# A change to a kernel

A Trainium2 kernel in raw Bass. Each change is traced through the code before it is run; then its result is given, and at the end why.

## The inputs

From the reference program:

~~~python
D_MODEL = 1024
BATCH = 1
SEQ = 256
DEPTH = 2
HEAD_DIM = 128
N_MEM_TOK = 256
MEM_HEADS = 4
MEM_W = MEM_HEADS * HEAD_DIM
A_GROUPS = ((128, 1), (512, 4), (2048, 16))
N_A_GROUPS = len(A_GROUPS)
A_HEADS = 8
A_W = A_HEADS * HEAD_DIM
B_Q_HEADS = 8
B_KV_HEADS = 2
B_GROUP = B_Q_HEADS // B_KV_HEADS
B_W = B_Q_HEADS * HEAD_DIM
B_KV_W = B_KV_HEADS * HEAD_DIM
MIX_W = A_W
BRANCH_W = MIX_W + MEM_W
IN_A = 3 * N_A_GROUPS * A_W + MEM_W + BRANCH_W
IN_B = B_W + 2 * B_KV_W + MEM_W + BRANCH_W
ROPE_THETA = 500000.0
ROT_DIM_A = HEAD_DIM // 4
AXIAL_THETA = 10000.0
GRID_W = 64
Q_BLOCK = 128
EPS = 1e-6
N_A = (DEPTH + 1) // 2
N_B = DEPTH // 2
HEAD_DIM_2 = 64
ROPE_THETA_2 = 10000.0
A_KV_HEADS = 2
A_WINDOW = 128
B_HEADS = 4
IDX_HEADS = 4
IDX_DIM = 64
IDX_TOPK_MAX = 256
IDX_W_SCALE = (IDX_HEADS * IDX_DIM) ** -0.5
C_HEADS = 4
C_NOPE = 64
C_ROPE = 32
C_V = 64
C_Q_RANK = 256
C_KV_RANK = 128
A_Q = A_HEADS * HEAD_DIM_2
A_KV = A_KV_HEADS * HEAD_DIM_2
B_KV = HEAD_DIM_2
def setup_inputs(seed=0):
    out = dict(first_inputs(seed))
    for name, value in second_inputs(seed + 1).items():
        if name != "x":
            out[name + "_2"] = value
    return out
def setup_inputs(seed=0):
    import zlib
    import numpy as np
    out = dict(_drawn_inputs(seed))
    spreads = {}
    factors = {'norm_g': 3.528,
     'mem_norm_g': 8.0,
     'mem_qn_g': 8.0,
     'mem_kn_g': 7.062,
     'qn_a': 8.0,
     'kn_a': 8.0,
     'qn_b': 8.0,
     'kn_b': 8.0,
     'attn_sinks_2': 22.945,
     'c_q_norm_g_2': 8.0,
     'c_kv_norm_g_2': 8.0}
    for name, (base, spread) in spreads.items():
        noise = np.random.default_rng([zlib.crc32(name.encode()), seed]).standard_normal(out[name].shape)
        drawn = base * np.exp(spread * noise) if base else spread * noise
        out[name] = __import__('jax').numpy.asarray(drawn.astype(out[name].dtype))
    for name, factor in factors.items():
        out[name] = (out[name] * factor).astype(out[name].dtype)
    return out
~~~

## The kernel

This version passes the check below. Parts that the changes do not touch are left out, as marked.

~~~python
TOK, D, P = 256, 1024, 128
BIG = 1e30
MARK = -3e38
def constants():
    import numpy as np
    f = np.float32
    parts, cols, at = ([], []), {}, [0, 0]
    def put(name, a, n=0):
        a = np.ascontiguousarray(a, dtype=f).reshape(P, -1)
        cols[name] = (at[n], at[n] + a.shape[1])
        at[n] += a.shape[1]
        parts[n].append(a)
# ... lines 13 to 18 left out
    at[1] = keep = at[0]
# ... lines 20 to 31 left out
    def angles(pos, dim, theta, second):
        e = np.arange(0, dim, 2, dtype=f) / f(dim)
        inv = f(1.0) / f(theta) ** e if second else f(theta) ** (-e)
# ... lines 35 to 54 left out
    def wait_ge(self, *points):
        for point in points:
            if point is not None and self.passed.get(id(point[0]), 0) < point[1]:
                self.passed[id(point[0])] = point[1]
                self.e.wait_ge(*point)
# ... lines 60 to 82 left out
class Bank:
    def __init__(self, t):
        self.t, self.free = t, None
def program(nc, t, out, cols, keep):
# ... lines 87 to 92 left out
    AX = mybir.AxisListType.X
# ... lines 94 to 111 left out
    const = sb("const", P, max(b for _, b in cols.values()))
# ... lines 113 to 119 left out
    X = sb("X", P, 2, D)
# ... lines 121 to 150 left out
    maskR = sb("maskR", P, 2, TOK, dt=F32R)
    identR = sb("identR", P, P, dt=F32R)
# ... lines 153 to 261 left out
    for n in OUT_ORDER_1:
        slab(f"o1{n}", 1024, by_rows(t["w_out"][1], 4 * n))
# ... lines 264 to 282 left out
    for h, (_, srcs) in enumerate(halves):
# ... lines 284 to 302 left out
    first_normed, first_turned, second_normed = sem("first_normed"), sem("first_turned"), sem("second_normed")
    d_mem, d_ln, d_u, d_late = [sem(f"d_mem{i}") for i in range(2)], sem("d_ln"), sem("d_u"), sem("d_late")
    own = {n: sem(f"{n}_did") for n in ("pe", "act", "dve", "pool", "sp")}
    way_sems = {(w, l, n): sem(f"{w}{l}_{n}_did") for w in ("all", "few") for l in range(2) for n in ("pe", "act", "dve")}
    banks = [Bank(ctx.enter_context(nc.psum_tensor(f"bank{i}", [P, 512], F32))) for i in range(8)]
    done, bank_of, counted = {}, BankOf(banks[0]), []
    def at(*event):
        return done[event] if counted else done.get(event)
    def landed(q):
        return w_landed[ring_of[q // 2]], 16 * ring_count[q // 2]
    def write(pe, act, dve, pool, sp, branch):
        for b in banks:
            b.free = None
        turn = {"proj": 0, "att": 0}
# ... lines 317 to 342 left out
        def dve_cut(until):
            while dve.cut < min(until, 2 * len(halves)):
                q = dve.cut
                dve.cut += 1
                dve.wait_ge((w_high, q + 1))
                hi, lo = quarter_parts(q)
                dve.e.tensor_tensor(lo, quarter_in_ring(q), hi.bitcast(F32), SUB).then_inc(w_low, 1)
        def slab_of(q):
            return next(n for n in slab_at if start(n) <= q < end(n))
        def pe_step():
            q = pe.q
            pe.q += 1
            name = slab_of(q)
            pe.wait_ge((w_low, q + 1))
            (pe_out_step if name[0] in "op" else pe_proj_step)(name, q - start(name), quarter_parts(q), q)
        def act_step():
            q = act.q
            act.q += 1
            act_cut(q + NQ - 1)
            if q + 1 in at_end and at_end[q + 1] in proj:
                act_proj_out(at_end[q + 1])
        def dve_step():
            dve.q += 1
            dve_cut(dve.q + NQ - 2)
        def move(lane, step):
            def ahead(n):
                while n and lane.q < lane.stop:
                    step()
                    n -= 1
            def to(name):
                while lane.q < end(name):
                    step()
            def upto(name, n=None):
                lane.stop = end(name) if n is None else start(name) + n
            return ahead, to, upto
        pe_ahead, pe_to, pe_upto = move(pe, pe_step)
        act_ahead, act_to, act_upto = move(act, act_step)
        dve_ahead, dve_to, dve_upto = move(dve, dve_step)
        def mm3(o, a, b, first, last):
            pe.e.matmul(o, a[0], b[0], start=first, stop=False)
            pe.e.matmul(o, a[0], b[1], start=False, stop=False)
            return pe.e.matmul(o, a[1], b[0], start=False, stop=last)
        def pe_idle(n, b):
# ... lines 386 to 391 stand in the diff
        def pe_proj_step(name, x, w, q):
            lhs, ready, _, _ = proj[name]
            width = slab_w[name]
            if x == 0:
                turn["proj"] ^= 2
                for i in range(2):
                    bank_of["proj", name, i] = banks[turn["proj"] + i]
            for i in range(2):
                b = bank_of["proj", name, i]
                if x == 0:
                    pe.wait_ge(b.free)
                    b.free = at("kept", name, i)
                for k in range(2):
                    kk = 2 * x + k
                    pe.wait_ge(ready(kk, i))
                    mm = mm3(b.t[:, 0:width], [z[:, kk, i * P:(i + 1) * P] for z in lhs], [z[:, k, :] for z in w], kk == 0, kk == 7)
                if i == 1:
                    mm.then_inc(w_used, 1)
                elif x == 3:
                    mm.then_inc(*pe.did("proj", name, 0))
            if x == 3:
                done["proj", name, 1] = (w_used, q + 1)
        def pe_proj_by_tiles(name, meanwhile):
            lhs, ready, _, _ = proj[name]
            width, q = slab_w[name], pe.q
            assert q == start(name)
            pe.q += 4
            turn["proj"] ^= 2
            for i in range(2):
                b = bank_of["proj", name, i] = banks[turn["proj"] + i]
                pe.wait_ge(b.free)
                b.free = at("kept", name, i)
                for kk in range(8):
                    if i == 0 and kk == 6:
                        meanwhile()
                    w = quarter_parts(q + kk // 2)
                    pe.wait_ge((w_low, q + kk // 2 + 1), ready(kk, i))
                    mm = mm3(b.t[:, 0:width], [z[:, kk, i * P:(i + 1) * P] for z in lhs], [z[:, kk % 2, :] for z in w], kk == 0, kk == 7)
                    if i == 1 and kk % 2 == 1:
                        mm.then_inc(w_used, 1)
                    elif kk == 7:
                        mm.then_inc(*pe.did("proj", name, 0))
            done["proj", name, 1] = (w_used, q + 4)
        def act_proj_out(name):
            _, _, dst, key = proj[name]
# ... lines 437 to 446 left out
        def pe_out_step(name, x, w, q):
            label = name[:2]
            order = {"o0": OUT_ORDER, "o1": OUT_ORDER_1}.get(label, [0, 1])
# ... lines 450 to 452 left out
            for i in range(2):
                for n in range(2):
                    b = banks[2 * i + n]
                    if k == 0:
                        pe.wait_ge(b.free)
                        b.free = at("added", label, i, n)
# ... lines 459 to 464 left out
            if k == steps - 1:
                turn["proj"] = 2
        def pe_out_last_two(label, meanwhile):
# ... lines 468 to 483 left out
            turn["proj"] = 2
        def dve_out(label, tiles=range(2)):
            dve.wait_ge((d_x, 16))
            for i in tiles:
                for n in range(2):
                    x = X[:, i, n * 512:(n + 1) * 512]
                    dve.wait_ge(at("out", label, i, n))
                    dve.e.scalar_tensor_tensor(x, x, 1.0, banks[2 * i + n].t[:, :], MUL, ADD).then_inc(*dve.did("added", label, i, n))
        def att_bank(event, free):
            turn["att"] = (turn["att"] + 1) % 4
            b = bank_of[event] = banks[4 + turn["att"]]
            pe.wait_ge(b.free)
            b.free = free
            return b
        def pe_flip(key, src, n, ready, taken="act"):
            for j0 in range(0, n, 2):
                k = min(2, n - j0)
                b = att_bank((*key, j0), at(*key, j0))
                pe.wait_ge(*ready)
# ... lines 503 to 548 left out
        def act_rows_norm(key, src, sq, *ready):
            ss = small(2, "ss", *key)
            for i in range(2):
                act.wait_ge(ready[min(i, len(ready) - 1)])
# ... lines 553 to 562 left out
        def act_head_norm(key, buf, ready, free, n=4, rope=True, off=0):
            w = n * P
            act.wait_ge(ready, *free)
# ... lines 566 to 604 left out
        class Unit:
            def __init__(self, name, i, nk, qh, kh, vh, dv, scale, mask, mx, den, emit, ready, v_ready, sink=None, k0=0, n_banks=None):
                self.name, self.i, self.nk, self.qh, self.kh, self.vh, self.dv, self.scale, self.mask = name, i, nk, qh, kh, vh, dv, scale, mask
                self.mx, self.den, self.emit, self.ready, self.v_ready, self.sink, self.k0 = mx, den, emit, ready, v_ready, sink, k0
# ... lines 609 to 615 left out
        def pe_scores(u, taken="exp"):
            n, i, k = u.nk * P, u.i, u.k0 * P
            for x in range(u.n_banks):
                att_bank(("scores", u.name, x), at(taken, u.name, x if u.n_banks == 2 else 1))
            if u.mask is not None:
                pe.wait_ge(at(*u.mask[1]))
                for x in range(u.n_banks):
                    pe.e.matmul(score_bank(u, x), identR[:, :], bc(u.mask[0].unsqueeze(1), [P, 4 // u.n_banks, n]), start=True, stop=False)
            pe.wait_ge(*u.ready)
# ... lines 625 to 664 left out
        def pe_turn(u):
            for kt in range(u.nk):
                b = att_bank(("turn", u.name, kt), at("emit", u.name) if kt == 0 else at("PT", u.name, 1))
# ... lines 668 to 670 left out
                tr.then_inc(*pe.did("turn", u.name, kt))
        def act_turn(u):
            for kt in range(u.nk):
                act.wait_ge(at("turn", u.name, kt))
                act.e.activation(u.PT[:, kt, :, :].rearrange("p h q -> p (h q)"), bank_of["turn", u.name, kt].t[:, :], COPY).then_inc(
                    *act.did("PT", u.name, kt))
        def pe_values(u):
            b = bank_of["turn", u.name, 0]
# ... lines 679 to 684 left out
        def dve_normalized(dst, dv):
            def emit(u):
                r = dve_one_over_sum(u)
                dve.wait_ge(at("values", u.name))
                dve.follow().tensor_tensor(dst, bank_of["turn", u.name, 0].t[:, 0:4 * dv].rearrange("p (h d) -> p h d", h=4),
# ... lines 690 to 725 left out
        def act_silu(name, step, *free):
            n = int(name[2])
            g, o = G[:, :, n * 512:(n + 1) * 512], T0[:, :, 512:1024]
            if step == 0:
                act.wait_ge(*free)
# ... lines 731 to 746 left out
        def pe_flip_y(label, a, n, src, *ready):
            for j0 in range(0, n, 2):
                b = att_bank(("yT", label, a + j0), at("yT", label, a + j0))
                pe.wait_ge(*ready)
# ... lines 751 to 761 left out
        def act_flip_y(label, a, n):
            for j0 in range(a, a + n, 2):
                (high, _), o = y_columns(label, j0)
# ... lines 765 to 771 left out
        def pe_flip_y_tile(label, a, i, src, ready):
            b = att_bank(("yT", label, a, i), at("yT", label, a, i))
            pe.wait_ge(ready)
# ... lines 775 to 780 left out
        def act_flip_y_tile(label, a, i):
            (high, _), o = y_columns_tile(label, a, i)
# ... lines 783 to 813 left out
        def group_emit(hb, g, i):
            def emit(u):
                values = bank_of["turn", u.name, 0].t[:, :]
# ... lines 817 to 827 left out
        def group_units(u):
            hb, g = UN[u]
            v = qkv[u % 2][2]
            return [Unit(("A", u, i), i, 1 if g else 2, lambda s: qT[:, s, :], lambda s: kT[:, s, :],
                         lambda s, kt, i=i: v[:, i if g else kt, s * P:(s + 1) * P], P, SC, (maskR[:, 0, 0:P] if g else maskR[:, i, :], ("mask", u)), mxA[:, g, i, :], denA[:, g, i, :], group_emit(hb, g, i),
# ... lines 833 to 844 left out
        def sp_first():
# ... lines 846 to 857 left out
            sp.e.dma_start(X[:, :, :], t["x"][0].rearrange("(t p) d -> p t d", p=P)).then_inc(d_x, 16)
# ... lines 859 to 874 left out
        def act_load_ln(l, n, *free):
            act.wait_ge(*free)
            for x, w in enumerate("gb"):
                act.e.dma_start(lnw[:, x, :], t[f"ln{n}_{w}_2"][l].unsqueeze(0).to_broadcast([P, D])).then_inc(d_ln, 16)
        def ln_loaded(l, n):
            return d_ln, 32 * (2 * l + n)
        def act_load_u(l, *free):
            act.wait_ge(*free)
# ... lines 883 to 885 left out
        def pe_layer_a():
            pe.wait_ge((d_id, 64))
            b = att_bank(("gains",), at("gcol"))
# ... lines 889 to 1005 left out
        def dve_layer_a():
            dve.wait_ge((d_id, 64))
            dve.e.tensor_copy(identR[:, :], ident).then_inc(*dve.did())
            dve.e.tensor_scalar(zeroR[:, :], ident[:, 0:1], 0.0, None, MUL).then_inc(*dve.did("identR"))
# ... lines 1010 to 1024 left out
            for u in range(6):
# ... lines 1026 to 1028 left out
                if g:
                    dve.follow().tensor_copy(maskR[:, 0, 0:P], K(f"mA{g}")).then_inc(*dve.did("mask", u))
                else:
                    dve.follow().tensor_copy(maskR[:, :, :], K("mA0", 2)).then_inc(*dve.did("mask", u))
# ... lines 1033 to 1148 left out
        def pe_layer_b():
# ... lines 1150 to 1155 left out
            pe_flip(("hT", "B"), chunk(X), 8, [at("added", "o0", 1, 1)])
# ... lines 1157 to 1173 left out
            def between(n):
# ... lines 1175 to 1180 left out
                if n == 7:
                    pe_gated("o1", 2, OUT_ORDER_1)
# ... lines 1183 to 1186 left out
                if n == 11:
                    pe_gated("o1", 0, OUT_ORDER_1)
# ... lines 1189 to 1191 left out
            pe_gated("o1", 1, OUT_ORDER_1)
            while pe.q < end("o11") - 2:
                pe_step()
            pe_out_last_two("o1", lambda i, d: pe_flip_x(0, 0, X, [at("added", "o1", 0, c) for c in range(2)]) if (i, d) == (1, 1) else None)
        def act_layer_b():
# ... lines 1197 to 1202 left out
            act_rows_norm(("x", 1), X, T0, at("added", "o0", 1, 1))
# ... lines 1204 to 1223 left out
            def between(n):
                if n == 6:
                    act_flip_y("o1", 0, 4)
# ... lines 1227 to 1249 left out
                if n == 11:
                    act_flip_y("o1", 4, 4)
# ... lines 1252 to 1258 left out
            act_flip_y("o1", 8, 4)
            act_to("o11")
        def dve_layer_b():
# ... lines 1262 to 1285 left out
            def between(n):
                if n % 2 == 0 and 0 < n < 12:
                    return
                if n == 7:
                    dve_flip_y("o1", 0, 4)
# ... lines 1291 to 1294 left out
                if n == 5:
                    dve_silu("g12")
                    dve_gated("o1", 2)
# ... lines 1298 to 1301 left out
                if n == 9:
                    dve_silu("g10")
                    dve_gated("o1", 0)
                if n == 11:
                    dve_flip_y("o1", 4, 4)
# ... lines 1307 to 1310 left out
            dve_gated("o1", 1)
            dve_ahead(2)
            dve_flip_y("o1", 8, 4)
            dve_to("o11")
            dve_out("o1", [0])
            dve_flip_x(0, 0)
            dve_out("o1", [1])
# ... lines 1318 to 1324 left out
        def dve_added(i, key, ready, sums_in=None):
            sums, mean = small(2, "sums", i, *key), small(1, "mean", i, *key)
            for c, x in enumerate(in_two(X[:, i, :])):
                dve.wait_ge(ready[c])
                dve.e.scalar_tensor_tensor(x, x, ALPHA, (sums_in or banks[2 * i:2 * i + 2])[c].t[:, :], MUL, ADD, accum_out=sums[:, c:c + 1]).then_inc(*dve.did("added", *key, i, c))
            dve.follow().tensor_scalar(mean, sums[:, 0:1], sums[:, 1:2], -1.0 / D, ADD, MUL).then_inc(*dve.did("mean", i, *key))
        def dve_middle(i, key, ln):
            dve.wait_ge(at("mean", i, *key), ln)
            for c, x in enumerate(in_two(X[:, i, :])):
                dve.e.scalar_tensor_tensor(in_two(middle[i])[c], x, small(1, "mean", i, *key), lnw[:, 0, c * 512:(c + 1) * 512], ADD, MUL).then_inc(
                    *dve.did("middle", *key, i, c))
        def dve_row_scale(i, key):
            dve.wait_ge(at("sum", "ln", i, *key))
            dve_root(("ln", i, *key), small(1, "ss", i, *key), 1, 1.0 / D, "eps5")
        def dve_scaled(i, key):
            r = small(1, "r", "ln", i, *key)
            dve.wait_ge(at("scale", "ln", i, *key))
            for c, x in enumerate(in_two(X[:, i, :])):
                mm = dve.e.scalar_tensor_tensor(x, in_two(middle[i])[c], r[:, 0:1], lnw[:, 1, c * 512:(c + 1) * 512], MUL, ADD)
                if key[-1] == 0:
                    mm.then_inc((first_normed, second_normed)[i], 1)
                else:
                    mm.then_inc(*dve.did("x", *key, i, c))
        def act_add_and_norm(i, key):
            ss = small(1, "ss", i, *key)
            act.wait_ge(at("mean", i, *key))
            act.e.activation(squares[:, :], X[:, i, :], SQUARE, bias=small(1, "mean", i, *key), accum_out=ss).then_inc(*act.did("sum", "ln", i, *key))
            act_root(("ln", i, *key), ss, 1, 1.0 / D, "eps5")
        def pe_flip_x(i, name, src, ready):
            for c, j0 in enumerate((0, 4)):
                b = att_bank(("xT", name, i, j0), (first_turned, c + 1) if name == "exit" else at("xT", name, i, j0))
                pe.wait_ge(ready[c])
                for j in range(4):
                    a = (j0 + j) * P
                    tr = pe.e.transpose(b.t[:, j * P:(j + 1) * P], src[:, i, a:a + P] if src is X else src[:, a:a + P], ident)
                tr.then_inc(*pe.did("turned", "xT", name, i, j0))
        def act_flip_x(i, name):
            for j0 in (0, 4):
                act.wait_ge(at("turned", "xT", name, i, j0))
                act.e.activation(hT[0][:, j0:j0 + 4, i * P:(i + 1) * P], bank_of["xT", name, i, j0].t[:, :].rearrange("p (j n) -> p j n", j=4),
                                 COPY).then_inc(*act.did("high", "xT", name, i, j0))
# ... lines 1366 to 1370 left out
        def act_flip_exit(way):
            for j0 in (0, 4):
                act.wait_ge(at("turned", "xT", "exit", 0, j0))
                act.e.activation(hT[0][:, j0:j0 + 4, 0:P], bank_of["xT", "exit", 0, j0].t[:, :].rearrange("p (j n) -> p j n", j=4),
                                 COPY).then_inc(*act.did("high", "exit", way, j0))
        def dve_flip_exit(way):
            for j0 in (0, 4):
                dve.wait_ge(at("high", "exit", way, j0))
                dve.e.tensor_tensor(hT[1][:, j0:j0 + 4, 0:P], bank_of["xT", "exit", 0, j0].t[:, :].rearrange("p (j n) -> p j n", j=4),
                                    hT[0][:, j0:j0 + 4, 0:P].bitcast(F32), SUB).then_inc(first_turned, 1)
        def dve_rotate(src, dst, n, w, c, s, *name, scratch=T0):
            h = w // 2
            tmp = scratch[:, :, 0:n * w].rearrange("p t (h d) -> p t h d", h=n)
            dve.follow().tensor_tensor(dst, src, bc(K(c, 2).unsqueeze(2), [P, 2, n, w]), MUL).then_inc(*dve.did())
            for x in range(2):
                dve.follow().tensor_tensor(tmp[:, :, :, x * h:(x + 1) * h], src[:, :, :, (1 - x) * h:(2 - x) * h],
                                           bc(K(s, 2)[:, :, x * h:(x + 1) * h].unsqueeze(2), [P, 2, n, h]), MUL).then_inc(*dve.did())
            dve.follow().tensor_tensor(dst, dst, tmp, ADD).then_inc(*dve.did(*name))
        def index_units(l):
            return [Unit(("I", l, i), i, i + 1, lambda s: qI[(s // 2) * 64:(s // 2) * 64 + 64, s % 2, :],
                         lambda s: kI[(s // 2) * 64:(s // 2) * 64 + 64, 0, :], None, 64, 1.0, None, None, None, None,
                         [at("qI", l, 0), at("kI", l, 0)], None, n_banks=2) for i in range(2)]
        def dve_by_pairs(i):
            def emit(u):
                r = dve_one_over_sum(u)
                y = Y[:, i, 512:768].rearrange("p (b a d) -> p a b d", a=2, b=2)
                dve.wait_ge(at("values", u.name))
                for x in range(2):
                    dve.follow().tensor_tensor(
                        y[:, x, :, :], bank_of["turn", u.name, 0].t[:, 128 * x:128 * x + 128].rearrange("p (b d) -> p b d", b=2),
                        bc(r[:, 2 * x:2 * x + 2].unsqueeze(2), [P, 2, 64]), MUL).then_inc(*dve.did("emit", u.name))
            return emit
        def mix_units(l):
            latent = [Unit(("C", l, i), i, i + 1, lambda s: qL[s // 2][0:96, s % 2, :], lambda s: kL[s // 2][0:96, s % 2, :], lambda s, kt: KVC[:, kt, s * P + 64:s * P + 128], 64,
                           96.0 ** -0.5, (maskC[:, i, 0:P * (i + 1)], ("maskC", l)), *few(i), dve_normalized(Y[:, i, 768:1024].rearrange("p (h d) -> p h d", h=4), 64),
                           [at("qL", l, 2), at("kL", l, 2)], [at("KVC", l, 1)]) for i in range(2)]
            windowed = [Unit(("W", l, x, i), i, i + 1, lambda s, x=x: qT[64 * x:64 * x + 64, s, :], lambda s, x=x: kT[64 * x:64 * x + 64, 0, :],
                             lambda s, kt, x=x: H2[:, kt, 640 + 64 * x:704 + 64 * x], 64, 0.125, (maskR[:, i, 0:P * (i + 1)], ("maskW", l)), *few(2 * x + i),
                             dve_normalized(Y[:, i, 256 * x:256 * x + 256].rearrange("p (h d) -> p h d", h=4), 64),
                             [at("qT3", l, 2), at("kT3", l, 0)], [kept(f"h{l}3")],
                             sink=R(f"sink{l}")[:, 4 * x:4 * x + 4]) for x in range(2) for i in range(2)]
            chosen = [Unit(("S", l, i), i, i + 1, lambda s: qI[(s // 2) * 64:(s // 2) * 64 + 64, s % 2, :],
                           lambda s: kI[(s // 2) * 64:(s // 2) * 64 + 64, 0, :], lambda s, kt: H2[:, kt, 1088:1152], 64, 0.125, (mB[:, i, 0:P * (i + 1)], ("chosen", l, i)),
                           *few(2 + i), dve_by_pairs(i), [at("qS", l, 0), at("kS", l, 0)], [kept(f"h{l}1")], n_banks=2) for i in range(2)]
# ... lines 1415 to 1431 stand in the diff
            pe_ahead(3)
            for j0, js in ((0, (0, 1)), (2, (2,))):
                b = att_bank(("cT", l, j0), at("cT", l, j0))
                pe.wait_ge(at("latent", l))
                for j in js:
                    for i in range(2):
                        tr = pe.e.transpose(b.t[:, (j - j0) * TOK + i * P:(j - j0) * TOK + (i + 1) * P], H2[:, i, 1476 + j * P:1604 + j * P], ident)
                tr.then_inc(*pe.did("turned", "cT", l, j0))
            pe_to(f"h{l}1")
            for name, width, chunks in (("QC", 384, (0, 1)), ("KVC", 512, (2,))):
                turn["proj"] ^= 2
                for i in range(2):
                    b = bank_of[name, l, i] = banks[turn["proj"] + i]
                    pe.wait_ge(b.free, at("cT", l, 0), at("cT", l, 2), (d_u, 32 * (l + 1)))
                    b.free = at(name, l, i)
                    for n, c in enumerate(chunks):
                        w = wuq[:, c, :] if name == "QC" else wukv[:, :]
                        mm = pe.e.matmul(b.t[:, 0:width], cT[:, c, i * P:(i + 1) * P], w, start=n == 0, stop=n == len(chunks) - 1)
                    mm.then_inc(*pe.did("product", name, l, i))
            pe_upto(f"h{l}3")
            pe_ahead(2)
            pe_flip(("qI", l), chunk(HR, 1024), 2, [at("index", l)])
            flip_one(("kI", l), lambda i: HR[:, i, 1280:1408])
            index = index_units(l)
            pe_ahead(1)
            pe_scores(index[0], "relu")
            pe_ahead(1)
            for name, src in (("qL", QC), ("kL", KF)):
                for j0 in (0, 2):
                    b = att_bank((name, l, j0), at(name, l, j0))
                    pe.wait_ge(at("turns", l))
                    for j in (j0, j0 + 1):
                        for i in range(2):
                            o = (j - j0) * TOK + i * P
                            tr = pe.e.transpose(b.t[0:96, o:o + P], src[:, i, 96 * j:96 * j + 96], ident)
                    tr.then_inc(*pe.did("turned", name, l, j0))
            pe_scores(index[1], "relu")
            latent, others = mix_units(l)
            def outputs(a, n, at_):
                pe_flip_y(f"p{l}", at_, n, lambda i, j: Y[:, i, (a + j) * P:(a + j + 1) * P], at("emit", {6: latent[1], 0: others[1], 2: others[3], 4: others[5]}[a].name))
            def between(n):
                pe_ahead(1)
                if n == 3:
                    pe_flip(("qT3", l), chunk(HR), 4, [at("queries", l)])
            pe_run(latent, between)
            flip_one(("kT3", l), lambda i: HR[:, i, 512:640], at("windowed", l))
            outputs(6, 2, 0)
            pe_upto(f"p{l}0", 2)
            def last_outputs(i):
                pe_flip_y_tile(f"p{l}", 6, i, lambda i, j: Y[:, i, (4 + j) * P:(5 + j) * P], at("emit", others[4 + i].name))
            def between(n):
                if n == 12:
                    last_outputs(0)
                if n % 2 == 0 and n:
                    pe_ahead(1)
                if n == 5:
                    pe_flip(("qS", l), chunk(HR, 640), 2, [at("sparse", l)])
                    flip_one(("kS", l), lambda i: HR[:, i, 896:1024], at("sparse", l))
                if n in OUT_AT:
                    outputs(*OUT_AT[n])
                    pe_upto(f"p{l}0", OUT_AT[n][2] + 2)
            pe_run(others, between)
            pe_out_last_two(f"p{l}", lambda i, d: last_outputs(1) if (i, d) == (0, 1) else None)
            assert pe.q == end(f"p{l}1")
            for i in range(2):
                pe_flip_x(i, ("router", l), middle[i], [at("middle", f"p{l}", i, c) for c in range(2)])
                pe_idle(4, banks[2 + i])
                b = banks[i]
                pe.wait_ge(b.free)
                b.free = at("logits", l, i)
                for k_ in range(8):
# ... lines 1503 to 1509 stand in the diff
            for m, v, a, n, first in (("before", ge, 0, 8, True), ("ones", ge[:, 0:4], 4, 4, False),
                                      ("ones", ge[:, 0:4], 8, 4, True), ("ones", ge[:, 4:8], 8, 4, False)):
                mm = pe.e.matmul(b.t[:, a:a + n], K(m), v, start=first, stop=not first)
            mm.then_inc(*pe.did("ranks", l))
            pe_idle(5, att_bank(("idle", l, 3), None))
        def flip_one(key, src, *ready):
            b = att_bank((*key, 0), at(*key, 0))
            pe.wait_ge(*ready)
            for i in range(2):
                tr = pe.e.transpose(b.t[:, i * P:(i + 1) * P], src(i), ident)
            tr.then_inc(*pe.did("turned", *key, 0))
        def act_mix_layer(l):
            if l == 0:
                act_flip_x(0, 0)
            act_cut(start(f"h{l}0") + 4)
            act_flip_x(1, l)
            act.wait_ge(at("shift product", l))
            act.e.activation(small(16, "shift", l), bank_of["shift", l].t[:, 0:16], COPY).then_inc(*act.did("shift", l))
            if l == 1:
                act_load_ln(1, 1, (second_normed, 2))
                act_load_u(1)
            act_upto(f"h{l}1")
            act_to(f"h{l}0")
            act.wait_ge(kept(f"h{l}0"))
            for i in range(2):
                for n, (a, w) in enumerate(((1476, 256), (1732, 128))):
                    act.e.activation(T0[:, i, 512 + 256 * n:512 + 256 * n + w], H2[:, i, a:a + w], SQUARE,
                                     accum_out=small(4, "ss4", l)[:, 2 * n + i:2 * n + i + 1]).then_inc(*act.did("sum", "c", l, n))
            act_ahead(1)
            for n, w in ((0, 256), (1, 128)):
                act_root(("c", l, n), small(4, "ss4", l)[:, 2 * n:2 * n + 2], 2, 1.0 / w, "eps6")
            act_ahead(2)
            act_flip(("cT", l), 3, cT)
            act_to(f"h{l}1")
            for name, dst, width in (("QC", QC, 384), ("KVC", KVC, 512)):
                for i in range(2):
                    act.wait_ge(at("product", name, l, i))
                    act.e.activation(dst[:, i, 0:width], bank_of[name, l, i].t[:, 0:width], COPY).then_inc(*act.did(name, l, i))
            act_upto(f"h{l}3")
            act_ahead(2)
            act_flip(("qI", l), 2, qI)
            act_flip(("kI", l), 1, kI)
            def relu(u):
                n = u.nk * P
                for x in range(u.n_banks):
                    act.wait_ge(at("scores", u.name, x))
                    act.e.activation(u.S[:, 4 // u.n_banks * x:4 // u.n_banks * (x + 1), 0:n], score_bank(u, x), ACT.Relu).then_inc(
                        *act.did("relu", u.name, x + 2 - u.n_banks))
            index = index_units(l)
            act_ahead(1)
            relu(index[0])
            act_ahead(1)
            for name, dst in (("qL", qL), ("kL", kL)):
                for j0 in (0, 2):
                    act.wait_ge(at("turned", name, l, j0))
                    act.e.activation(dst[j0 // 2][0:96, :, :], bank_of[name, l, j0].t[0:96, :].rearrange("p (j n) -> p j n", j=2), COPY).then_inc(
                        *act.did(name, l, j0))
            relu(index[1])
            latent, others = mix_units(l)
            def between(n):
                act_ahead(1)
                if n == 3:
                    act_flip(("qT3", l), 4, qT)
            act_run(latent, between)
# ... lines 1574 to 1598 left out
            for i in range(2):
                act.wait_ge(at("x", f"p{l}", i, 1))
                act.e.activation(xs[0][:, i, :], X[:, i, :], COPY).then_inc(*act.did("xs_high", l, i))
# ... lines 1602 to 1604 left out
        def dve_mix_layer(l):
# ... lines 1606 to 1610 left out
            dve.follow().tensor_copy(maskR[:, :, :], K("mW", 2)).then_inc(*dve.did("maskW", l))
# ... lines 1612 to 1652 left out
            def best(i, rounds):
                w = W[:, i, 0:P * (i + 1)]
                for _ in range(rounds):
# ... lines 1656 to 1706 left out
            for i in range(2):
                dve_added(i, (f"p{l}",), [at("out", f"p{l}", i, c) for c in range(2)])
                dve_middle(i, (f"p{l}",), ln_loaded(l, 1))
            for i in range(2):
                dve_row_scale(i, (f"p{l}",))
            dve_scaled(0, (f"p{l}",))
# ... lines 1713 to 1716 left out
        def dve_xs_low(l, i):
            dve.wait_ge(at("xs_high", l, i))
            dve.follow().tensor_tensor(xs[1][:, i, :], X[:, i, :], xs[0][:, i, :].bitcast(F32), SUB).then_inc(*dve.did("xs", l))
        def dve_route(l):
# ... lines 1721 to 1747 left out
            dve_scaled(1, (f"p{l}",))
# ... lines 1749 to 1776 left out
        def pe_all(l):
            way = ("all", l)
            for i in range(2):
                pe_flip_x(i, ("again", l), X, [at("xs", l)] * 2)
            b = att_bank((*way, "gT"), at(*way, "gT"))
# ... lines 1782 to 1785 left out
            def down(e):
                for k_ in range(2):
                    w = pe_quarter()
                    pe.wait_ge(at(*way, "hid", e))
                    for i in range(2):
                        for n in range(2):
                            b = banks[2 * i + n]
                            if e == 0 and k_ == 0:
                                pe.wait_ge(b.free)
                                b.free = at("added", *way, i, n)
# ... lines 1796 to 1799 left out
            for e in range(16):
                b = att_bank((*way, "row", e), at(*way, "row", e))
                pe.wait_ge(at(*way, "gT"))
                pe.e.matmul(b.t[:, 0:TOK], ident[0:16, e:e + 1].to_broadcast([16, P]), gT[:, :], start=True, stop=True).then_inc(*pe.did(*way, "turned", "row", e))
                two = [att_bank((*way, "up", e, n), at(*way, "hid_of", e, n)) for n in range(2)]
# ... lines 1805 to 1824 left out
        def act_all(l):
            way = ("all", l)
            for i in range(2):
                act_flip_x(i, ("again", l))
# ... lines 1829 to 1854 left out
                if e:
                    down_weights()
            down_weights()
            act_finish(l, way)
        def dve_all(l):
            way = ("all", l)
            dve_cut(start(f"gu{l}0") + NQ - 1)
            dve_gates(l, way)
            for i in range(2):
                dve_flip_x(i, ("again", l))
            g, ex = T0[:, 0, 0:512], T0[:, 1, 0:512]
            g2 = g.rearrange("p (a b) -> p a b", a=2)
            def go(n):
                dve.q += n
                dve_cut(dve.q + NQ - 2)
            for e in range(16):
                for q in range(4):
                    go(1)
                dve.wait_ge(at(*way, "hid_of", e, 0))
                dve.follow().tensor_scalar(ex, ex, 1.0, None, ADD).then_inc(*dve.did())
                dve.follow().reciprocal(ex, ex).then_inc(*dve.did())
                dve.follow().tensor_tensor(g, g, ex, MUL).then_inc(*dve.did())
                dve.wait_ge(at(*way, "up", e, 1))
                dve.follow().tensor_tensor(g, g, bank_of[(*way, "up", e, 1)].t[:, :], MUL).then_inc(*dve.did(*way, "hid_of", e, 1))
                dve.wait_ge(at(*way, "row", e))
                dve.follow().tensor_tensor(g2, g2, bc(GB[:, e % 2, :].unsqueeze(1), [P, 2, TOK]), MUL).then_inc(*dve.did(*way, "gated", e))
                dve.wait_ge(at(*way, "hid_high", e))
                z = hid[2 * (e % 2):2 * (e % 2) + 2]
                dve.e.tensor_tensor(z[1][:, :, :], g2, z[0][:, :, :].bitcast(F32), SUB).then_inc(*dve.did(*way, "hid", e))
                if e:
                    go(1)
                    go(1)
            go(1)
            go(1)
            dve_finish(l, way, [[at(*way, "down", 15)] * 2] * 2)
        def act_finish(l, way):
            if l:
                ss = small(2, "ss2", *way)
                for i in range(2):
                    act.wait_ge(at("mean", i, *way))
                    act.follow().activation(squares[:, :], X[:, i, :], SQUARE, bias=small(1, "mean", i, *way), accum_out=ss[:, i:i + 1]).then_inc(*act.did("sum", "ln", *way))
                act_root(("ln", *way), ss, 2, 1.0 / D, "eps5")
# ... lines 1897 to 1904 stand in the diff
                    dve_added(i, way, ready[i], sums_in[i])
                for i in range(2):
                    dve_middle(i, way, ln_loaded(l, 2))
                dve.wait_ge(at("sum", "ln", *way))
                r = dve_root(("ln", *way), small(2, "ss2", *way), 2, 1.0 / D, "eps5")
                dve.wait_ge(at("scale", "ln", *way))
                for i in range(2):
# ... lines 1912 to 1924 stand in the diff
                    for c in range(2):
                        sp.wait_ge(at("x", *way, i, c))
                        sp.e.dma_start(out[0, i * P:(i + 1) * P, c * 512:(c + 1) * 512], X[:, i, c * 512:(c + 1) * 512]).then_inc(d_out, 16)
        def pe_few(l):
            way = ("few", l)
            for x in range(2):
                for k_ in range(8):
                    event = (*way, "xg", x, k_)
                    if k_ % 2:
                        b = att_bank(event, at(*event))
                    else:
                        b = bank_of[event] = banks[k_ // 2]
                        pe.wait_ge(b.free)
                        b.free = at(*event)
                    for i in range(2):
                        pe.wait_ge(at("slots", l, i), at("xs", l) if x else at("xs_high", l, i))
                        mm = pe.e.matmul(b.t[:, :], xs[x][:, i, k_ * P:(k_ + 1) * P], OH[:, i, :], start=i == 0, stop=i == 1)
                    mm.then_inc(*pe.did(*way, "gathered", x, k_))
            def slot_gates():
                b = att_bank((*way, "gates"), at(*way, "slot_gate"))
                pe.wait_ge(at(*way, "gates"))
                for g in range(4):
                    for i in range(2):
                        mm = pe.e.matmul(b.t[:, 4 * g:4 * g + 4], OH[:, i, g * P:(g + 1) * P].bitcast(F32), SG[:, i, 4 * g:4 * g + 4], start=i == 0, stop=i == 1)
                mm.then_inc(*pe.did(*way, "slot_gates"))
            def turned(e):
                b = att_bank((*way, "turn", e), at(*way, "gh", e))
                pe.wait_ge(at(*way, "hid", e))
                for f_ in range(2):
                    tr = pe.e.transpose(b.t[:, f_ * P:(f_ + 1) * P], T0[:, e % 2, 256 + f_ * P:256 + (f_ + 1) * P], ident)
                tr.then_inc(*pe.did(*way, "turned", e))
            def down(e):
                g, x = e // 4, e % 2
                for k_ in range(2):
                    w = pe_quarter()
                    pe.wait_ge(at(*way, "gh", e))
                    for n in range(2):
                        b = banks[2 * (g % 2) + n]
                        first = e % 4 == 0 and k_ == 0
                        if first:
                            pe.wait_ge(b.free)
                            b.free = at(*way, "ys", g, n)
                        mm = mm3(b.t[:, :], [z[:, k_, :] for z in gh[2 * x:2 * x + 2]], [z[:, 0, n * 512:(n + 1) * 512] for z in w],
# ... lines 1968 to 1972 left out
            def back(i, g0, g1):
                for n in range(2):
                    if g0 == 0:
                        if i:
                            b = att_bank((*way, "back", 1, n), at("added", *way, i, n))
                        else:
                            b = bank_of[(*way, "back", 0, n)] = banks[n]
                            pe.wait_ge(b.free)
                            b.free = at("added", *way, i, n)
# ... lines 1982 to 1990 left out
            for e in range(16):
                g = e // 4
                if e == 15:
                    turn["att"] = 3
                b = att_bank((*way, "up", e), at(*way, "hid", e))
# ... lines 1996 to 2008 left out
                if e in (1, 2):
                    i = e - 1
                    b = att_bank((*way, "OHT", i), at(*way, "OHT", i))
# ... lines 2012 to 2024 left out
            if l == 0:
                pe_idle(10, att_bank((*way, "idle"), None))
        def act_few(l):
# ... lines 2028 to 2034 left out
            def turned(e):
# ... lines 2036 to 2038 left out
                act.e.activation(gh[2 * (e % 2)][:, :, :], bank_of[(*way, "turn", e)].t[:, 0:256].rearrange("p (f n) -> p f n", f=2), COPY).then_inc(
# ... lines 2040 to 2071 left out
        def dve_few(l):
# ... lines 2073 to 2081 left out
            def turned(e):
                dve.wait_ge(at(*way, "gh_high", e))
                z = gh[2 * (e % 2):2 * (e % 2) + 2]
                dve.e.tensor_tensor(z[1][:, :, :], bank_of[(*way, "turn", e)].t[:, 0:256].rearrange("p (f n) -> p f n", f=2),
# ... lines 2086 to 2116 left out
        def experts(l):
# ... lines 2118 to 2121 left out
            free = [b.free for b in banks]
            def way(name, programs):
                for lane, place_ in zip(lanes, places):
                    lane.q, lane.cut = place_
                for b, f in zip(banks, free):
                    b.free = f
# ... lines 2128 to 2135 left out
                for b in banks:
                    b.free = None
# ... lines 2138 to 2156 left out
    def both(l, first, second):
        first()
        second()
# ... lines 2160 to 2189 left out
~~~

## The check

Each version is built for the chip and then run in the instruction-level simulator with its race detector on. The run must end, and the outputs must be finite and agree with the reference within bounds. A version can fail by a data race, a semaphore race, a deadlock, NaN or inf, wrong values, a read of memory that it has not written, or a refusal by the build. The simulator fills memory that was never written with NaN and refuses most reads of bytes that still belong to an earlier tile.

## Change 1, to the kernel above

~~~diff
--- before.py
+++ after.py
@@ -386,6 +386,12 @@
             pe.wait_ge(at("identR"), b.free)
             for _ in range(n):
                 pe.e.matmul(b.t[:, :], identR[:, :], bc(zeroR[:, 0:1], [P, 512]), start=True, stop=True)
+        def pe_mask_products(b):
+            pe.wait_ge(b.free)
+            for move, wide in ((maskR[:, :, :].rearrange("p t n -> p (t n)"), P), (maskR[:, :, :].rearrange("p t n -> p n t"), P),
+                               (maskR[:, :, :].rearrange("p t n -> p (t n)"), 64)):
+                for _ in range(4):
+                    pe.e.matmul(b.t[0:wide, :], identR[:, 0:wide], move, start=True, stop=True)
         proj = {}
         def to_heads(name, lhs, ready, dst, key=None):
             proj[name] = (lhs, ready, dst, key)
@@ -1415,17 +1421,21 @@
             return latent, windowed + chosen
         OUT_AT = {5: (0, 2, 2), 9: (2, 2, 4)}
         def pe_mix_layer(l):
-            if l:
-                turn["att"] = 3
-                pe_flip_x(0, "exit", X, [(first_normed, 1), (first_normed, 2)])
-            second = [at("added", "o1", 1, c) if l == 0 else (second_normed, c + 1) for c in range(2)]
-            def second_tile():
-                pe_flip_x(1, l, X, second)
+            def shift_product():
                 bias = att_bank(("shift", l), at("shift", l))
                 pe.wait_ge((d_late, 32))
                 for k_ in range(8):
                     mm = pe.e.matmul(bias.t[:, 0:16], gcol[:, 32 + 8 * l + k_:33 + 8 * l + k_].to_broadcast([P, P]), wr[:, k_, :], start=k_ == 0, stop=k_ == 7)
                 mm.then_inc(*pe.did("shift product", l))
+            if l:
+                turn["att"] = 3
+                shift_product()
+                pe_flip_x(0, "exit", X, [(first_normed, 1), (first_normed, 2)])
+            second = [at("added", "o1", 1, c) if l == 0 else (second_normed, c + 1) for c in range(2)]
+            def second_tile():
+                pe_flip_x(1, l, X, second)
+                if l == 0:
+                    shift_product()
             turn["proj"] = 2
             pe_proj_by_tiles(f"h{l}0", second_tile)
             pe_upto(f"h{l}1")
@@ -1503,7 +1513,7 @@
                     pe.wait_ge(at("xT", ("router", l), i, k_ - k_ % 4))
                     mm = pe.e.matmul(b.t[:, 0:16], xT[:, k_, i * P:(i + 1) * P], wr[:, k_, :], start=k_ == 0, stop=k_ == 7)
                 mm.then_inc(*pe.did("router", l, i))
-            pe_idle(12, att_bank(("idle", l, 2), None))
+            pe_mask_products(att_bank(("idle", l, 2), None))
             b = att_bank(("rank", l), at("rank", l))
             ge = small(8, "ge", l)
             pe.wait_ge(at("groups", l), (d_late, 32))
@@ -1897,8 +1907,7 @@
                 return
             for i in range(2):
                 act_add_and_norm(i, way)
-                if i == 0:
-                    act_flip_exit(way)
+            act_flip_exit(way)
         def dve_finish(l, way, ready, sums_in=(None, None)):
             if l:
                 for i in range(2):
@@ -1912,13 +1921,15 @@
                     for c, x in enumerate(in_two(X[:, i, :])):
                         dve.e.scalar_tensor_tensor(x, in_two(middle[i])[c], r[:, i:i + 1], lnw[:, 1, c * 512:(c + 1) * 512], MUL, ADD).then_inc(*dve.did("x", *way, i, c))
                 return
-            for i in range(2):
-                dve_added(i, way, ready[i], sums_in[i])
-                dve_middle(i, way, ln_loaded(l, 2))
-                dve_row_scale(i, way)
-                dve_scaled(i, way)
-                if i == 0:
-                    dve_flip_exit(way)
+            dve_added(0, way, ready[0], sums_in[0])
+            dve_middle(0, way, ln_loaded(l, 2))
+            dve_added(1, way, ready[1], sums_in[1])
+            dve_row_scale(0, way)
+            dve_scaled(0, way)
+            dve_middle(1, way, ln_loaded(l, 2))
+            dve_flip_exit(way)
+            dve_row_scale(1, way)
+            dve_scaled(1, way)
         def sp_finish(l, way):
             if l == 1:
                 for i in range(2):
~~~

### Trace

1. The diff, hunk by hunk.
 - New `pe_mask_products(b)`: 12 float32r matmuls reading `maskR` and `identR`, output to a PSUM bank. It waits on `b.free` only.
 - `pe_mix_layer`: the router shift product becomes `shift_product()`. For l == 0 it stays after `pe_flip_x(1, l, ...)`. For l == 1 it runs before the exit flips. It takes an attention bank and touches `gcol`, `wr`, `d_late` and the events "shift product" and "shift".
 - `pe_idle(12, ...)` becomes `pe_mask_products(...)`.
 - `act_finish`, l == 0: `act_flip_exit(way)` moves behind both `act_add_and_norm` calls.
 - `dve_finish`, l == 0: both `dve_added` come earlier, and `dve_flip_exit` runs after `dve_middle(1)`.

2. Mask products: who wrote the data? `maskR` is written by `tensor_copy(maskR[:, :, :], K("mW", 2))` with event ("maskW", l). The windowed units carry that event as their mask, and `pe_scores` runs `pe.wait_ge(at(*u.mask[1]))` before them, earlier on the PE queue. `identR` was waited for by `pe_idle(4, ...)` just above. The next printed writer of `maskR` is mix layer 1, behind a DVE routing step that needs the PE's "ranks" matmuls. Those follow the products, and the Trainium skill's TensorE page says matmuls complete in program order. The read is ordered on both sides.

3. Mask products: shapes. `maskR` is [P, 2, 256], so both rearrangements give 512 elements and fill 512 fp32, one 2 KiB bank. The third form uses 64 stationary columns and 64 output partitions starting at 0. `att_bank` already waited for the old `free` and set it to None, so the second wait is empty; the next user of the bank is the PE first. The "p n t" view steps 256 innermost, which costs speed only, as far as the skill states. Nothing reads the bank's product.

4. Bank rotation in `pe_mix_layer(1)`, by hand. `att_bank` does `turn = (turn + 1) % 4` and picks `banks[4 + turn]`.
 - Before the change: start at 3; exit j0=0 gets bank 4, exit j0=4 bank 5, `pe_flip_x(1, 1)` banks 6 and 7, shift bank 4.
 - After the change: start at 3; shift gets turn 0, bank 4; exit j0=0 bank 5; exit j0=4 bank 6; `pe_flip_x(1, 1)` j0=0 bank 7; j0=4 turn 0, bank 4 again.
 `pe_proj_by_tiles` takes `banks[turn["proj"] + i]` only, from banks 0 to 3, so it does not move the attention turn.

5. Is bank 4 free when the early shift product writes it? The join leaves `b.free` None, so no wait on the bank guards it here. On the "all" way the PE has waited for ("hid", 15), which lies behind the readers of the last row and up banks. On the "few" way the down products of expert 15 wait for ("gh", 15), behind `up` and `turn` of 15. The old order wrote banks 4 and 5 after `first_normed` 1 and 2, while `dve_added(1)` was still to come, so its sums sit elsewhere. This closes on the printed waits; part of the few loop is left out.

6. Exit j0=4 now writes bank 6, which could hold second-tile sums on the few way. `dve_added(1, ...)` now stands before `dve_scaled(0, way)`, whose increments are `first_normed`, and `pe_flip_x` waits for `ready[c]` before the transposes. VectorE is a strict FIFO by the skill, and the mean, root and scale waits lie between them. That use is ordered.

7. Which event releases bank 4 after the shift product? `bias = att_bank(("shift", l), at("shift", l))` sets `b.free` to the count of ("shift", 1). Then `pe_flip_x(1, 1, X, second)` with j0=4 calls `att_bank`, which runs `pe.wait_ge(b.free)`. The PE therefore stands on ("shift", 1) before it issues the four transposes and their `did("turned", "xT", 1, 1, 4)`.

8. Who produces ("shift", 1)? The printed ACT program, unchanged by the diff, is `act_flip_x(1, l)`, then `act.wait_ge(at("shift product", l))`, then the COPY with `act.did("shift", l)`. Does ACT reach that copy without the flip? `act_flip_x` loops `for j0 in (0, 4)` and begins each trip with `act.wait_ge(at("turned", "xT", name, i, j0))`. Trip j0=0 passes, since the transposes in bank 7 complete. Trip j0=4 waits for ("turned", "xT", 1, 1, 4).

9. The cycle: PE, before the j0=4 transposes, waits for ("shift", 1) from ACT. ACT, before the shift copy, waits for the j0=4 transposes from PE. No third engine performs either event. Could an earlier wait have made `passed` cover ("shift", 1)? It is a later point on ACT's counter than the flip's own `did("high", ...)`, and no PE wait on a later ACT point lies between; the exit flips wait only on `first_normed` and on None. The wait is therefore real.

10. Layer 0 for comparison: `second_tile` issues the flip first and the shift product after it, so the flip's banks are not held by the shift event, and ACT's order matches. Layer 0 proceeds to the experts.

11. Finish order for l == 0: ACT does sum 0, root 0, sum 1, root 1, then the exit flip. DVE does added 0, middle 0, added 1, row scale 0, scaled 0, middle 1, then the exit flip, which waits for ACT's "high". ACT needs mean 1, given by `dve_added(1)` before that point, and DVE's roots of tile 0 precede it on ACT. If `act_root(1)` needs only its own sum, as its arguments (`ss`, "eps5") indicate, no cycle arises here. Its body is left out.

12. Weighing: the mask products and the finish reordering read as ordered. The reuse of bank 4 in mix layer 1 makes PE and ACT wait on each other on every schedule and on either expert way. The forecast is a hang at the start of mix layer 1, in the second tile's second flip.

Verdict before the run: it deadlocks (chance of passing: 3 in 100).

### Result

The version deadlocked.

~~~text
DeadlockException: Deadlock detected!
simulate(): machine quiescent with 13 timeline(s) still parked — deadlock:
  Core 0: ACT waits for PE, PE waits for ACT.
  The program has branches, so an instruction said to be still to come may never run.
  Core 0: ACT is stuck at I-12304 (Activation, kernel.py:1370): pe_did (Sem122) is 271 and must be >= 272. PE I-12598 (Matmult, kernel.py:1365) would add 1, but comes 4 instructions after I-12594, where PE is stuck; 73 more instructions would add to it.
  Core 0: PE is stuck at I-12594 (EventSemaphore, just before kernel.py:1365): act_did (Sem123) is 471 and must be >= 473. ACT I-12304 (Activation, kernel.py:1370) would add 1, but ACT is stuck at it; 104 more instructions would add to it.
  Core 0: SP is stu
~~~

## Trying a fix

Steps 7 to 9 name this fault: ACT's missing 272 on pe_did is the j0=4 turn, PE's missing 473 on act_did is ("shift", 1), two increments past 471. The SP line is cut. In layer 1 ACT must copy the shift before its second-tile flip.

~~~diff
--- before.py
+++ after.py
@@ -1533,8 +1533,10 @@
                 act_flip_x(0, 0)
             act_cut(start(f"h{l}0") + 4)
-            act_flip_x(1, l)
+            if l == 0:
+                act_flip_x(1, l)
             act.wait_ge(at("shift product", l))
             act.e.activation(small(16, "shift", l), bank_of["shift", l].t[:, 0:16], COPY).then_inc(*act.did("shift", l))
             if l == 1:
+                act_flip_x(1, l)
                 act_load_ln(1, 1, (second_normed, 2))
                 act_load_u(1)
~~~

ACT now copies the shift before either second-tile flip in layer 1, so bank 4 is released without needing the j0=4 turn; layer 0 keeps its order. ACT had already left the reordered finish when it stuck. The copy now precedes second_normed, so a reused small buffer or a left-out wait leaning on the old order could race. Both seem unlikely. Chance of passing: 88 in 100.

The patched version passed the check.

The run confirms that this order completes in the simulator; the patched version was not run on a chip. The patch cures the fault and keeps every line of the change. It gives up layer 1's old ACT order, flip before copy. "must copy the shift before its second-tile flip" is too strong: a copy between the j0=0 and j0=4 trips would also release bank 4 in time. The forecast's buffer risk rested on left-out lines.

## Why change 1 failed

The deciding rule comes from the code: two in-order queues deadlock when each waits for an increment that stands behind the other's wait. Before the change, the shift product came after both flips, so PE's order matched ACT's. The hang page of the Trainium skill names unsatisfiable waits as a cause, so a chip would hang too (not run).

The trace in hindsight. The forecast before the run was right, by the right cause. Steps 4, 7, 8 and 9 decided it, and they hold. Step 1 errs on a side point: only `dve_added(1, ...)` moves earlier, while `dve_added(0, ...)` stood first before the change too; step 11 lists the new order rightly. The message settles step 9's question whether the wait was real. Step 5 rested partly on left-out lines of the few way, and step 11 on the unprinted body of `act_root`. The patched version keeps the mask products and the new finish order, so the simulator also accepted those, though no run tested either alone.

To carry over. When work that takes a rotating PSUM bank is moved on one engine, rerun the rotation to its next user of that bank. Then check that the engine releasing the bank reaches its release before any wait on that next user's result or on work behind it in the same queue.
